# Narrower near-bias window in the score geometry of the differential-attention phase

A Trainium2 kernel in Tile, reviewed for correctness before it was run.

## The reference

~~~python
import math
import jax, jax.numpy as jnp
from jax import lax
import numpy as np
D_MODEL = 1024
BATCH = 1
SEQ = 1024
DEPTH = 2
DEC_BATCH = 1
DEC_SEQ = 64
PAST_LEN = 256
CHUNK = 64
Q_BLOCK = 128
H_G = 4
DV_G = D_MODEL // (2 * H_G)
DK_G = DV_G // 2
GATE_RANK = 16
GATE_NORMALIZER = 16.0
H_D = 4
DH_D = D_MODEL // (4 * H_D)
NUM_BUCKETS = 32
MAX_DISTANCE = 128
D_FF = 2816
CONV_W = 3
EPS = 1e-6
PROJ_SPLITS = (H_G * DK_G, H_G * DK_G, H_G * DV_G, H_G * DV_G, GATE_RANK,
               H_D * 2 * DH_D, H_D * 2 * DH_D, H_D * 2 * DH_D)
D_PROJ = sum(PROJ_SPLITS)
MIX_WIDTH = H_G * DV_G + H_D * 2 * DH_D
kernel_name = "hybrid_gla_diffattn_streaming_step"
def rms_norm(x, w):
    xf = x.astype(jnp.float32)
    y = xf * lax.rsqrt(jnp.mean(xf * xf, axis=-1, keepdims=True) + EPS)
    return (y * w.astype(jnp.float32)).astype(x.dtype)
def lambda_init(layer):
    return 0.8 - 0.6 * math.exp(-0.3 * layer)
def t5_bias(qpos, kpos, table):
    rel = kpos[None, :] - qpos[:, None]
    nb = NUM_BUCKETS // 2
    max_exact = nb // 2
    ret = (rel > 0).astype(jnp.int32) * nb
    n = jnp.abs(rel)
    nf = jnp.maximum(n, 1).astype(jnp.float32)
    large = max_exact + (jnp.log(nf / max_exact) / math.log(MAX_DISTANCE / max_exact)
                         * (nb - max_exact)).astype(jnp.int32)
    large = jnp.minimum(large, nb - 1)
    bucket = ret + jnp.where(n < max_exact, n, large)
    return jnp.transpose(table[bucket].astype(jnp.float32), (2, 0, 1))
def gla_chunked(q, k, v, log_a, s0):
    B, T, H, _ = q.shape
    DV = v.shape[-1]
    C = min(CHUNK, T)
    N = T // C
    def blocks(t):
        return t.reshape(B, N, C, H, t.shape[-1]).transpose(1, 0, 3, 2, 4)
    q, k, v, log_a = blocks(q), blocks(k), blocks(v), blocks(log_a)
    G = jnp.cumsum(log_a, axis=-2)
    G_last = G[..., -1:, :]
    q_dec = q * jnp.exp(G)
    k_inv = k * jnp.exp(-G)
    k_end = k * jnp.exp(G_last - G)
    causal = jnp.tril(jnp.ones((C, C), dtype=bool))
    A = jnp.where(causal, jnp.einsum('nbhid,nbhjd->nbhij', q_dec, k_inv), 0.0)
    o_intra = jnp.einsum('nbhij,nbhjv->nbhiv', A, v)
    upd = jnp.einsum('nbhjd,nbhjv->nbhdv', k_end, v)
    decay = jnp.exp(G_last[..., 0, :])
    def step(S, inp):
        dec, u, qd = inp
        o = jnp.einsum('bhid,bhdv->bhiv', qd, S)
        return dec[..., None] * S + u, o
    s_final, o_inter = lax.scan(step, s0, (decay, upd, q_dec))
    o = (o_intra + o_inter).transpose(1, 0, 3, 2, 4).reshape(B, T, H, DV)
    return o, s_final
def diff_attention(q, k, v, pos0, lam, table):
    B, H, T, _, DH = q.shape
    K = k.shape[2]
    QB = min(Q_BLOCK, T)
    nblk = T // QB
    scale = DH ** -0.5
    kpos = jnp.arange(K, dtype=jnp.int32)
    qb_all = q.reshape(B, H, nblk, QB, 2, DH).transpose(2, 0, 1, 3, 4, 5)
    starts = pos0 + jnp.arange(nblk, dtype=jnp.int32) * QB
    def one(args):
        qb, start = args
        qpos = start + jnp.arange(QB, dtype=jnp.int32)
        mask = (kpos // CHUNK)[None, :] <= (qpos // CHUNK)[:, None]
        bias = t5_bias(qpos, kpos, table)
        s = jnp.einsum('bhqmd,bhkmd->mbhqk', qb, k) * scale + bias
        s = jnp.where(mask, s, -jnp.inf)
        p = jax.nn.softmax(s, axis=-1)
        a = p[0] - lam * p[1]
        return jnp.einsum('bhqk,bhkv->bhqv', a, v)
    out = lax.map(one, (qb_all, starts))
    return out.transpose(1, 2, 0, 3, 4).reshape(B, H, T, 2 * DH)
def trunk_layer(x, layer, past_k, past_v, gla_state, conv_state, t5_table,
                w_in, w_gate_up, b_gate_up, gla_norm, lam_params, diff_norm, w_out,
                ln_mix_pre, ln_mix_post, ln_ffn_pre, ln_ffn_post,
                w_ffn_up, conv_w, conv_b, w_ffn_down):
    f32 = jnp.float32
    B, T, _ = x.shape
    pos0 = past_k.shape[2]
    h = rms_norm(x, ln_mix_pre)
    proj = h @ w_in
    idx = np.cumsum(PROJ_SPLITS)[:-1].tolist()
    qg, kg, vg, rg, gd, qd, kd, vd = jnp.split(proj, idx, axis=-1)
    qg = qg.reshape(B, T, H_G, DK_G).astype(f32) * DK_G ** -0.5
    kg = kg.reshape(B, T, H_G, DK_G).astype(f32)
    vg = vg.reshape(B, T, H_G, DV_G).astype(f32)
    log_a = jax.nn.log_sigmoid((gd @ w_gate_up + b_gate_up).astype(f32)) / GATE_NORMALIZER
    log_a = log_a.reshape(B, T, H_G, DK_G)
    og, gla_new = gla_chunked(qg, kg, vg, log_a, gla_state.astype(f32))
    og = rms_norm(og, gla_norm).reshape(B, T, H_G * DV_G) * jax.nn.silu(rg.astype(f32))
    qd = qd.reshape(B, T, H_D, 2, DH_D).transpose(0, 2, 1, 3, 4).astype(f32)
    kd = kd.reshape(B, T, H_D, 2 * DH_D).transpose(0, 2, 1, 3)
    vd = vd.reshape(B, T, H_D, 2 * DH_D).transpose(0, 2, 1, 3)
    k_all = jnp.concatenate([past_k.astype(kd.dtype), kd], axis=2).astype(f32)
    k_all = k_all.reshape(B, H_D, pos0 + T, 2, DH_D)
    v_all = jnp.concatenate([past_v.astype(vd.dtype), vd], axis=2).astype(f32)
    lp = lam_params.astype(f32)
    lam_0 = lambda_init(layer)
    lam = jnp.exp(jnp.sum(lp[0] * lp[1])) - jnp.exp(jnp.sum(lp[2] * lp[3])) + lam_0
    od = diff_attention(qd, k_all, v_all, pos0, lam, t5_table)
    od = rms_norm(od, diff_norm) * (1.0 - lam_0)
    od = od.transpose(0, 2, 1, 3).reshape(B, T, H_D * 2 * DH_D)
    mix = jnp.concatenate([og, od], axis=-1).astype(x.dtype) @ w_out
    x = x + rms_norm(mix, ln_mix_post)
    h = rms_norm(x, ln_ffn_pre)
    up = h @ w_ffn_up
    ext = jnp.concatenate([conv_state.astype(up.dtype), up], axis=1)
    c = conv_b
    for i in range(CONV_W):
        c = c + conv_w[i] * ext[:, i:i + T]
    g, u = jnp.split(c, 2, axis=-1)
    y = jax.nn.gelu(g, approximate=True) * u
    x = x + rms_norm(y @ w_ffn_down, ln_ffn_post)
    return (x, kd, vd, gla_new.astype(gla_state.dtype), ext[:, -(CONV_W - 1):])
def setup_inputs(seed: int = 0) -> dict:
    key = jax.random.key(seed)
    ks = jax.random.split(key, 24)
    nrm = lambda k, shape, s=1.0: jax.random.normal(k, shape, jnp.float32) * s
    F2 = 2 * D_FF
    return {
        "x_prompt": nrm(ks[0], (BATCH, SEQ, D_MODEL)),
        "x_sample": nrm(ks[1], (DEC_BATCH, DEC_SEQ, D_MODEL)),
        "cache_k": nrm(ks[2], (DEPTH, DEC_BATCH, H_D, PAST_LEN, 2 * DH_D)),
        "cache_v": nrm(ks[3], (DEPTH, DEC_BATCH, H_D, PAST_LEN, 2 * DH_D)),
        "state_gla": nrm(ks[4], (DEPTH, DEC_BATCH, H_G, DK_G, DV_G)),
        "state_conv": nrm(ks[5], (DEPTH, DEC_BATCH, CONV_W - 1, F2)),
        "t5_table": nrm(ks[6], (NUM_BUCKETS, H_D), 0.5),
        "w_in": nrm(ks[7], (DEPTH, D_MODEL, D_PROJ), D_MODEL ** -0.5),
        "w_gate_up": nrm(ks[8], (DEPTH, GATE_RANK, H_G * DK_G), GATE_RANK ** -0.5),
        "b_gate_up": nrm(ks[9], (DEPTH, H_G * DK_G), 0.1),
        "gla_norm": 1.0 + nrm(ks[10], (DEPTH, DV_G), 0.02),
        "lam_params": nrm(ks[11], (DEPTH, 4, DH_D), 0.1),
        "diff_norm": 1.0 + nrm(ks[12], (DEPTH, 2 * DH_D), 0.02),
        "w_out": nrm(ks[13], (DEPTH, MIX_WIDTH, D_MODEL), MIX_WIDTH ** -0.5),
        "ln_mix_pre": 1.0 + nrm(ks[14], (DEPTH, D_MODEL), 0.02),
        "ln_mix_post": 1.0 + nrm(ks[15], (DEPTH, D_MODEL), 0.02),
        "ln_ffn_pre": 1.0 + nrm(ks[16], (DEPTH, D_MODEL), 0.02),
        "ln_ffn_post": 1.0 + nrm(ks[17], (DEPTH, D_MODEL), 0.02),
        "w_ffn_up": nrm(ks[18], (DEPTH, D_MODEL, F2), D_MODEL ** -0.5),
        "conv_w": nrm(ks[19], (DEPTH, CONV_W, F2), CONV_W ** -0.5),
        "conv_b": nrm(ks[20], (DEPTH, F2), 0.01),
        "w_ffn_down": nrm(ks[21], (DEPTH, D_FF, D_MODEL), D_FF ** -0.5),
    }
def reference(x_prompt, x_sample, cache_k, cache_v, state_gla, state_conv, t5_table,
              w_in, w_gate_up, b_gate_up, gla_norm, lam_params, diff_norm, w_out,
              ln_mix_pre, ln_mix_post, ln_ffn_pre, ln_ffn_post,
              w_ffn_up, conv_w, conv_b, w_ffn_down):
    dt = x_prompt.dtype
    def layer_weights(l):
        return (t5_table, w_in[l], w_gate_up[l], b_gate_up[l], gla_norm[l], lam_params[l],
                diff_norm[l], w_out[l], ln_mix_pre[l], ln_mix_post[l], ln_ffn_pre[l],
                ln_ffn_post[l], w_ffn_up[l], conv_w[l], conv_b[l], w_ffn_down[l])
    y = x_prompt
    kp, vp, gp, cp = [], [], [], []
    for l in range(DEPTH):
        empty_k = jnp.zeros((BATCH, H_D, 0, 2 * DH_D), dt)
        zero_s = jnp.zeros((BATCH, H_G, DK_G, DV_G), jnp.float32)
        zero_c = jnp.zeros((BATCH, CONV_W - 1, 2 * D_FF), dt)
        y, k_new, v_new, s_new, c_new = trunk_layer(y, l, empty_k, empty_k, zero_s, zero_c,
                                                   *layer_weights(l))
        kp.append(k_new); vp.append(v_new); gp.append(s_new); cp.append(c_new)
    y_prompt = y
    y = x_sample
    ksm, vsm, gsm, csm = [], [], [], []
    for l in range(DEPTH):
        y, k_new, v_new, s_new, c_new = trunk_layer(y, l, cache_k[l], cache_v[l], state_gla[l],
                                                   state_conv[l], *layer_weights(l))
        ksm.append(k_new); vsm.append(v_new); gsm.append(s_new); csm.append(c_new)
    y_sample = y
    return (y_prompt, y_sample,
            jnp.stack(kp), jnp.stack(vp), jnp.stack(gp), jnp.stack(cp),
            jnp.stack(ksm), jnp.stack(vsm), jnp.stack(gsm), jnp.stack(csm))
_drawn_inputs = setup_inputs
def setup_inputs(seed=0):
    import zlib
    import numpy as np
    out = dict(_drawn_inputs(seed))
    spreads = {}
    factors = {'gla_norm': 3.712, 'diff_norm': 3.032, 'ln_ffn_post': 3.202, 'conv_b': 4.112}
    for name, (base, spread) in spreads.items():
        noise = np.random.default_rng([zlib.crc32(name.encode()), seed]).standard_normal(out[name].shape)
        drawn = base * np.exp(spread * noise) if base else spread * noise
        out[name] = __import__('jax').numpy.asarray(drawn.astype(out[name].dtype))
    for name, factor in factors.items():
        out[name] = (out[name] * factor).astype(out[name].dtype)
    return out
~~~

## The kernel before

This version passed the check below.

Parts that the change does not touch are left out, as marked.

~~~python
import math
from collections import deque
from contextlib import ExitStack
import concourse.bass as bass
import concourse.tile as tile
from concourse import mybir
from concourse.masks import make_identity
from concourse._compat import with_exitstack
F32 = mybir.dt.float32
F32R = mybir.dt.float32r
U8 = mybir.dt.uint8
AF = mybir.ActivationFunctionType
ALU = mybir.AluOpType
AX = mybir.AxisListType
D = 1024
SEQ = 1024
DEC = 64
PAST = 256
T = SEQ + DEC
DEPTH = 2
FF = 2816
F2 = 2 * FF
NF = FF // 128
EPS = 1e-6
GROUPS = ((0, 384), (384, 384), (768, 320))
WSLOT = 1088
O_QG, O_KG, O_VG, O_RG, O_GD, O_QD, O_KD, O_VD = 0, 256, 512, 1024, 1536, 1552, 2064, 2576
NK = SEQ + PAST + DEC
BIG = 1.0e30
NC = 4
HT = T // 2
Q = HT // 2
NP = 7 * (NF - NC)
SKIPS = (0, 1)
CHUNKS = ((0, 4), (4, 8), (8, 12), (12, 15), (15, 18))
# ... lines 36 to 43 left out
def hybrid_kernel(ctx: ExitStack, tc: tile.TileContext,
# ... lines 45 to 51 left out
    sb = ctx.enter_context(tc.tile_pool(name="sb", bufs=1))
    pp = ctx.enter_context(tc.tile_pool(name="pp", bufs=1, space=bass.MemoryType.PSUM))
    dr = ctx.enter_context(tc.tile_pool(name="dr", bufs=1, space=bass.MemoryType.DRAM))
    ctx.enter_context(tc.manual_schedule())
    XH = sb.tile([128, 8, T], F32R, name="XH")
    XL = sb.tile([128, 8, T], F32R, name="XL")
    MH = sb.tile([128, 4, T], F32R, name="MH")
    ML = sb.tile([128, 4, T], F32R, name="ML")
    WH = sb.tile([128, 4 * WSLOT], F32R, name="WH")
    WL = sb.tile([128, 4 * WSLOT], F32R, name="WL")
    RAW = sb.tile([128, 2 * WSLOT], F32, name="RAW")
    ACC = sb.tile([128, 8 * T], F32, name="ACC")
    IDR = sb.tile([128, 128], F32R, name="IDR")
    IDN = sb.tile([128, 128], F32, name="IDN")
    RB = sb.tile([128, T], F32, name="RB")
    SQ = sb.tile([128, T], F32, name="SQ")
    TMP = sb.tile([128, 3088], F32, name="TMP")
    OGT = sb.tile([128, 768], F32, name="OGT")
    MSK = sb.tile([128, 2, 128], U8, name="MSK")
    VC = sb.tile([128, DEPTH, 300], F32, name="VC")
    CO = sb.tile([128, 2, 2, 44], F32, name="CO")
    HALO = sb.tile([128, 8, 2], F32, name="HALO")
    ONE = sb.tile([128, 1], F32, name="ONE")
    EPC = sb.tile([128, 1], F32, name="EPC")
    NEGH = sb.tile([128, 4], F32, name="NEGH")
    RS = sb.tile([128, 9], F32, name="RS")
    SML = sb.tile([128, 64], F32, name="SML")
    LAM = sb.tile([128, DEPTH], F32, name="LAM")
    PS = pp.tile([128, 8, 512], F32, name="PS")
    XS = dr.tile([128, 8, T], F32, name="XS")
    QSd = dr.tile([4, 2, 128, T], F32, name="QSd")
    KSd = dr.tile([4, 2, 128, NK], F32, name="KSd")
    VSd = dr.tile([T, 512], F32, name="VSd")
    BNR = dr.tile([4, 129 * 383], F32, name="BNR")
    BND = dr.tile([4, 128, 512], F32, name="BND")
    YD = dr.tile([NF, 128, T], F32, name="YD")
# ... lines 88 to 110 left out
    V = Vector()
# ... lines 112 to 207 left out
    def fetch(n):
        while st["dma"] <= min(n, len(units) - 1):
            u = st["dma"]
            units[u][0](RAW[:, (u % 2) * WSLOT:(u % 2 + 1) * WSLOT])
# ... lines 212 to 236 left out
    def want(n):
        n = min(n, len(units) - 1)
        while st["prep"] <= n:
            u = st["prep"]
# ... lines 241 to 247 left out
    PASSES = ((0, 0), (0, 1), (1, 0))
# ... lines 249 to 311 left out
    for l in range(DEPTH):
        L = {}
        W = w_in[l]
# ... lines 315 to 494 left out
    XST = ACC[:, 0:4096].rearrange("p (r c) -> p r c", r=4)
    XWT = ACC[:, 4096:6144].rearrange("p (r c) -> p r c", r=2)
    XTT = ACC[:, 6144:8192].rearrange("p (r c) -> p r c", r=2)
# ... lines 498 to 555 left out
    def lam_cols():
        ORW = TMP[0:1, 2562:2690]
# ... lines 558 to 577 left out
    TB = sb.tile([128, 128], F32, name="TB")
# ... lines 579 to 586 left out
    E = [ACC[:, i * T:(i + 1) * T] for i in range(3)]
    GV = ACC[:, 3264:5568].rearrange("p (t c) -> p t c", t=9)
    GR = ACC[:, 5568:7872].rearrange("p (t c) -> p t c", t=9)
    SR = ACC[:, 7872:8384].rearrange("p (r c) -> p r c", r=4)
    KE = ACC[:, 8384:8640].rearrange("p (r c) -> p r c", r=2)
    GDT = SQ
    T32 = TMP[:, 0:768].rearrange("p (r c) -> p r c", r=2)
    KOUT = TMP[:, 768:1152]
    ASB = TMP[:, 1152:1664].rearrange("p (r h c) -> p r h c", r=2, h=2)
    VEV = TMP[:, 1664:2176].rearrange("p (r c) -> p r c", r=2)
    SPB = TMP[:, 1664:2432]
    OG = OGT.rearrange("p (r c) -> p r c", r=3)
    GDS = TMP[:, 3072:3088]
    WGU = TMP[0:16, 2720:2848]
    SST = TMP[:, 2720:2848]
    SQJ = TMP[:, 2848:2976]
    DECC = TMP[:, 2976:2993]
    GL = TMP[:, 2993:3010]
    def gate(l, p):
        nc.sync.dma_start(WGU, w_gate_up[l, :, p * 128:(p + 1) * 128])
        bg = VC[:, l, 296 + p:297 + p]
        for g in range(3):
# ... lines 609 to 612 left out
            act(e[0], PS[:, b, :n], AF.Abs, bias=bg)
            V.tensor_scalar(e[1], PS[:, b, :n], bg, 0.0, ALU.add, ALU.min)
            act(e[0], e[0], AF.Exp, scale=-1.0)
            yield 1.5
# ... lines 617 to 698 left out
            ms = SML[r, 8 + 2 * (t % 4):10 + 2 * (t % 4)]
            V.tensor_scalar(ms, ms, 1.0 / 128, EPS, ALU.mult, ALU.add)
            nc.gpsimd.tensor_tensor(ms, ms, NEGH[r, 0:2], ALU.pow)
        def v2c(t):
            r = slice(0, 128) if t < 8 else slice(64, 128)
            ms = SML[r, 8 + 2 * (t % 4):10 + 2 * (t % 4)]
            for h in range(2):
                o = OG[r, t % 3, h * 128:(h + 1) * 128]
                V.tensor_scalar(o, o, ms[:, h:h + 1], None, ALU.mult)
        def s3(t):
            for h in range(2):
                hc = slice(h * 128, (h + 1) * 128)
                if t < 8:
                    flip(PS[:, 3, 128 + h * 128:256 + h * 128], OG[:, t % 3, hc], IDN)
                else:
                    flip(PS[:, 3, 128 + h * 128:192 + h * 128], OG[64:, t % 3, hc], IDN[64:, 64:])
        def v3(t):
            t0, n = (t * 128, 128) if t < 8 else (SEQ, 64)
            src = PS[:, 3, 128:384].rearrange("p (h c) -> p h c", h=2)[:, :, :n]
            hi = MH[:, 2 * p:2 * p + 2, t0:t0 + n]
            gn = VC[:, l, 298:299]
            act(hi, src, AF.Copy, scale=gn)
            V.scalar_tensor_tensor(ML[:, 2 * p:2 * p + 2, t0:t0 + n], src, gn, f(hi), ALU.mult, ALU.subtract)
        stages = ((v1, 2), (s0, 0), (s1, 1), (v2c, 5), (s2, 2), (v2b, 4), (s3, 6), (v2, 3), (v3, 6), (v0, 0))
        for i in range(9 + 6):
            for fn, lag in stages:
                if 0 <= i - lag < 9:
                    fn(i - lag)
            done.add(("gla", l, p, i))
            yield 3.1
    def ev_vg(l, p, t):
        def ev(b):
            act(GV[:, t], PS[:, b, 0:256], AF.Copy, scale=RS[:, t:t + 1])
            if p == 0:
                act(GDS, PS[:, b, 256:272], AF.Copy, scale=RS[:, t:t + 1])
        return ev
    def gd_t(t):
        b = 7
        r0, n, t0 = (0, 128, t * 128) if t < 8 else (64, 64, SEQ)
        flip(PS[0:16, b, 0:n], GDS[r0:], IDN[r0:, r0:])
        act(GDT[0:16, t0:t0 + n], PS[0:16, b, 0:n], AF.Copy)
    def ev_rg(t):
        def ev(b):
            act(GR[:, t], PS[:, b, 0:256], AF.Copy, scale=RS[:, t:t + 1])
        return ev
    def ev_kg(g):
        t0, n = GROUPS[g]
        def ev(b):
            for i in (1, 2):
                e = E[i][:, t0:t0 + n]
                V.tensor_tensor(e, PS[:, b, :n], e, ALU.mult)
        return ev
    def ev_qg(g):
        t0, n = GROUPS[g]
        def ev(b):
            e = E[0][:, t0:t0 + n]
            V.scalar_tensor_tensor(e, PS[:, b, :n], 0.125, e, ALU.mult, ALU.mult)
        return ev
    def late_buf():
        st["spill"] += 1
        r = (L["wo"][1][1] % 2) * WSLOT
        return (SPB if st["spill"] % 2 else RAW[:, r:r + 768]).bitcast(F32R)
    def split_out(src, n, pieces, late=False):
        buf = late_buf() if late else spill_buf()
        sp = buf[:, 0:2 * n].rearrange("p (a c) -> p a c", a=2)
        act(sp[:, 0], src, AF.Copy)
        V.tensor_tensor(sp[:, 1], src, f(sp[:, 0]), ALU.subtract)
        for a, w, d in pieces:
            nc.gpsimd.dma_start(d.rearrange("a p c -> p a c"), f(sp[:, :, a:a + w]))
    def next_t32(n):
        st["t32"] += 1
        return T32[:, st["t32"] % 2, :n]
    def ev_qd(l, h, g):
        t0, n = GROUPS[g]
        def ev(b):
            x = next_t32(n)
            V.scalar_tensor_tensor(x, PS[:, b, :n], -0.125, RB[:, t0:t0 + n], ALU.mult, ALU.mult)
            split_out(x, n, [(0, n, QSd[h, :, :, t0:t0 + n])], h == 3)
        return ev
    def ev_kd(l, h, g):
        t0, n = GROUPS[g]
        def ev(b):
            x = next_t32(n)
            V.tensor_tensor(x, PS[:, b, :n], RB[:, t0:t0 + n], ALU.mult)
            cols = [(0, n, t0)] if g < 2 else [(0, 256, t0), (256, 64, SEQ + PAST)]
            split_out(x, n, [(a, w, KSd[h, :, :, c:c + w]) for a, w, c in cols], h == 3)
            def kout():
                b2 = bank()
                for j in range(3):
                    w = 64 if 3 * g + j == 8 else 128
                    flip(PS[:w, b2, j * 128:(j + 1) * 128], x[:, j * 128:j * 128 + w], IDN)
                if g < 2:
                    act(KOUT, PS[:, b2, 0:384], AF.Copy)
                    nc.scalar.dma_start(k_prompt[l, 0, h, t0:t0 + 384].rearrange("(a p) c -> p a c", p=128),
                                      KOUT.rearrange("p (a c) -> p a c", a=3))
                else:
                    act(KOUT[:, 0:256], PS[:, b2, 0:256], AF.Copy)
                    act(KOUT[0:64, 256:384], PS[0:64, b2, 256:384], AF.Copy)
                    nc.gpsimd.dma_start(k_prompt[l, 0, h, t0:t0 + 256].rearrange("(a p) c -> p a c", p=128),
                                      KOUT[:, 0:256].rearrange("p (a c) -> p a c", a=2))
                    nc.gpsimd.dma_start(k_sample[l, 0, h], KOUT[0:64, 256:384])
            later.append(kout)
        return ev
    later = []
    def run_later(keep=0):
        n = st.get("later", 0) if keep else len(later)
        for _ in range(n):
            later.pop(0)()
        st["later"] = len(later)
    def cache_prep(l):
        c = TMP[:, 1664:2176].rearrange("p (h a c) -> p h a c", h=2, a=2)
        def load(h):
            nc.sync.dma_start(c[:, h % 2], cache_k[l, 0, h].rearrange("(a p) c -> p a c", p=128))
        load(0)
        load(1)
        yield 3.5
        for h in range(4):
            for a in range(2):
                flip(PS[:, 6, a * 128:(a + 1) * 128], c[:, h % 2, a], IDN)
            if h < 2:
                load(h + 2)
            split_out(PS[:, 6, 0:256], 256, [(0, 256, KSd[h, :, :, SEQ:SEQ + PAST])])
            yield 2.0
    def ev_vd(l, s, t):
        def ev(b):
            x = VEV[:, t % 2]
            act(x, PS[:, b, 0:256], AF.Copy, scale=RS[:, t:t + 1])
            x3 = x.rearrange("p (h c) -> p h c", h=2)
            if t < 8:
                nc.sync.dma_start(v_prompt[l, 0, 2 * s:2 * s + 2, t * 128:(t + 1) * 128].rearrange("h t c -> t h c"), x3)
                nc.sync.dma_start(VSd[t * 128:(t + 1) * 128, s * 256:(s + 1) * 256], x)
            else:
                nc.sync.dma_start(v_sample[l, 0, 2 * s:2 * s + 2].rearrange("h t c -> t h c"), x3[64:])
                nc.sync.dma_start(VSd[SEQ:T, s * 256:(s + 1) * 256], x[64:])
        return ev
    xhf = XH.rearrange("p k t -> p (k t)")
    def stacks(l, h):
        if h % 2 == 0:
            s0, s1, s2 = [((lay[l]["base"] + i) % 4) * WSLOT for i in range(3)]
            a, c = WH[:, s2:s2 + 2 * WSLOT], WL[:, s2:s2 + 2 * WSLOT]
            q = [a[:, 0:T], a[:, T:2 * T]]
            o = PAST + DEC
            e = WL[:, s1:s1 + 2 * o]
            kh = [(c[:, 0:SEQ], c[:, SEQ:NK]), (WL[:, s0:s0 + SEQ], e[:, 0:o])]
            kl = [(WH[:, s0:s0 + SEQ], c[:, NK:NK + o]), (WH[:, s1:s1 + SEQ], e[:, o:2 * o])]
            bn = c[:, NK + o:NK + o + 512]
        else:
            a = xhf
            q = [a[:, 0:T], a[:, T:2 * T]]
            o = 2 * T
            two = lambda i: (a[:, o + i * NK:o + i * NK + SEQ], a[:, o + i * NK + SEQ:o + (i + 1) * NK])
            kh = [two(0), two(1)]
            kl = [two(2), two(3)]
            bn = a[:, o + 4 * NK:o + 4 * NK + 512]
        return q, kh, kl, bn
    def kcols(k, k0, n):
        return k[0][:, k0:k0 + n] if k0 < SEQ else k[1][:, k0 - SEQ:k0 - SEQ + n]
    VB = ACC[:, 0:2816].rearrange("p (r t c) -> p r t c", r=2, t=11)
    P0 = ACC[:, 2816:5888].rearrange("p (r c) -> p r c", r=3)
    P1 = ACC[:, 5888:7936].rearrange("p (r c) -> p r c", r=2)
    AT = TMP[:, 0:2048].rearrange("p (r c) -> p r c", r=2)
    OD = TMP[:, 2048:2560].rearrange("p (r c) -> p r c", r=4)
    OSQ = TMP[:, 2560:2688]
    def load_q(l, h):
        q, kh, kl, bn = stacks(l, h)
        nc.sync.dma_start(f(bn), BND[h])
        for m in range(2):
            for hl in range(2):
                nc.sync.dma_start(f(q[m][64 * hl:64 * hl + 64]), QSd[h, hl, 64 * m:64 * m + 64])
    def load_k(l, h, which, parts=(1, 0)):
        q, kh, kl, bn = stacks(l, h)
        for m, hl in which:
            for p in parts:
                c0, c1 = ((0, SEQ), (SEQ, NK))[p]
                for half in range(2):
                    nc.sync.dma_start(f((kh, kl)[hl][m][p][64 * half:64 * half + 64]),
                                      KSd[h, hl, 64 * m:64 * m + 64, c0:c1])
    def load_v(l, h):
        v = VB[:, h % 2]
        nc.sync.dma_start(v[:, 0:8], VSd[0:SEQ, h * 128:(h + 1) * 128].rearrange("(t p) c -> p t c", p=128))
        nc.sync.dma_start(v[0:64, 8], VSd[SEQ:T, h * 128:(h + 1) * 128])
        nc.sync.dma_start(v[:, 9:11], cache_v[l, 0, h].rearrange("(t p) c -> p t c", p=128))
    def load_head(l, h):
        load_q(l, h)
        load_k(l, h, ((0, 0), (0, 1), (1, 0), (1, 1)))
        load_v(l, h)
    C_STEPS = (0, 1, 1, 1, 1)
    PERMS = ((8, 2, 3, 4, 6, 5, 7, 1, 0),) * 3 + ((2, 1, 0, 4, 6, 5, 7, 3, 8),)
    WANTS = (27, 27)
    def phase_b(l, wo, head_hook, after=lambda: None):
        items = [(h, i) for h in range(4) for i in PERMS[h]]
        half = []
        for h, i in items:
            small_k = i < 4 or i == 8
            half.append(sum(1 for x in half if x is not None) % 2 ^ 1 if small_k else None)
        def geom(j):
            h, i = items[j]
            if i == 8:
                return 64, 320, SEQ, 0, [(0, SEQ, 128, None), (128, SEQ + 128, 192, 0)]
            K = (i + 1) * 128
            w = min(256, K)
            far = K - w
            n0 = far if far <= 256 else min(512, far - (256 if far > 512 else 0))
            base = 512 - n0 if far > 256 else 0
            pieces = [(base, 0, n0, None)] if far else []
            if far > n0:
                pieces.append((512, n0, far - n0, None))
            pieces.append((base + far, far, w, 256 - w))
            return 128, K, i * 128, base, pieces
        def sview(j, m):
            rows, K, q0, base, pieces = geom(j)
            o = m * 1024 + base + 512 * (half[j] or 0)
            return psf[:rows, o:o + K]
        def S(j, m):
            h, i = items[j]
            rows, K, q0, base, pieces = geom(j)
            q, kh, kl, bn = stacks(l, h)
            lq = q[m][:, q0:q0 + rows]
            for c0, k0, n, bc in pieces:
                c0 += m * 1024 + 512 * (half[j] or 0)
                o = psf[:rows, c0:c0 + n]
                mm(o, lq, kcols(kh[m], k0, n), start=True, stop=False)
                mm(o, lq, kcols(kl[m], k0, n), start=False, stop=bc is None)
                if bc is not None:
                    mm(o, IDR[:, :rows], bn[:, bc:bc + n], start=False, stop=False)
                    mm(o, IDR[:, :rows], bn[:, 256 + bc:256 + bc + n], start=False, stop=True)
        def small(j, a, n=1):
            o = 16 + (j % 6) * 8 + a
            return SML[:geom(j)[0], o:o + n]
        def MIN(j, m):
            V.tensor_reduce(small(j, m), sview(j, m), AX.X, ALU.min)
        def EXP(j, m):
            rows, K = geom(j)[:2]
            dst = (P0[:rows, j % 3, :K], P1[:rows, j % 2, :K])[m]
            act(dst, sview(j, m), AF.Exp, bias=small(j, m), scale=-1.0, accum_out=small(j, 2 + m))
        def C1(j):
            V.reciprocal(small(j, 4, 2), small(j, 2, 2))
        def C2(j):
            V.tensor_scalar(small(j, 6), small(j, 2), small(j, 5), LAM[:geom(j)[0], l:l + 1], ALU.mult, ALU.mult)
        def C3(j):
            rows, K = geom(j)[:2]
            p0 = P0[:rows, j % 3, :K]
            V.scalar_tensor_tensor(p0, P1[:rows, j % 2, :K], small(j, 6), p0, ALU.mult, ALU.add)
        def TR(j):
            rows, K = geom(j)[:2]
            for k0 in range(0, K, 128):
                w = min(128, K - k0)
                flip(PS[:w, 4 + (half[j] or k0 // 512), k0 % 512:k0 % 512 + rows], P0[:rows, j % 3, k0:k0 + w], IDN[:rows, :rows])
        def EV(j):
            rows, K = geom(j)[:2]
            for k0 in range(0, K, 512):
                n = min(512, K - k0)
                b = 4 + (half[j] or k0 // 512)
                if rows == 128:
                    act(AT[:, j % 2, k0:k0 + n], PS[:, b, :n], AF.Copy)
                else:
                    for kb in range(0, n, 128):
                        w = min(128, n - kb)
                        act(AT[:w, j % 2, k0 + kb:k0 + kb + rows], PS[:w, b, kb:kb + rows], AF.Copy)
        def PV(j):
            h, i = items[j]
            rows, K = geom(j)[:2]
            b = 6 + j % 2
            vt = (9, 10, 8) if i == 8 else tuple(range(8))
            nb = (K + 127) // 128
            for kb in range(nb):
                w = min(128, K - kb * 128)
                mm(PS[:rows, b, 0:128], AT[:w, j % 2, kb * 128:kb * 128 + rows], VB[:w, h % 2, vt[kb]],
                   start=kb == 0, stop=kb == nb - 1)
        def O1(j):
            rows = geom(j)[0]
            act(OD[:rows, j % 4], PS[:rows, 6 + j % 2, 0:128], AF.Copy, scale=small(j, 4))
        def O2(j):
            rows = geom(j)[0]
            act(OSQ[:rows], OD[:rows, j % 4], AF.Square, accum_out=small(j, 7))
        def O3(j):
            rows = geom(j)[0]
            o = OD[:rows, j % 4]
            ms = small(j, 7)
            nc.gpsimd.tensor_scalar(ms, ms, 1.0 / 128, EPS, ALU.mult, ALU.add)
            nc.gpsimd.tensor_tensor(ms, ms, NEGH[:rows, 0:1], ALU.pow)
            nc.gpsimd.tensor_scalar(o, o, ms, 1.0, ALU.mult, ALU.mult)
        def OT(j):
            rows = geom(j)[0]
            flip(PS[:, 6 + j % 2, 128:128 + rows], OD[:rows, j % 4], IDN[:rows, :rows])
        def oh(j):
            rows, K, q0 = geom(j)[:3]
            return (items[j][0], slice(q0, q0 + rows), PS[:, 6 + j % 2, 128:128 + rows], VC[:, l, 299:300])
        def OHH(j):
            h, q, src, dn = oh(j)
            act(XL[:, h, q], src, AF.Copy, scale=dn)
        def OHL(j):
            h, q, src, dn = oh(j)
            V.scalar_tensor_tensor(XL[:, 4 + h, q], src, dn, f(XL[:, h, q]), ALU.mult, ALU.subtract)
        N = len(items)
        order = (("S0", 0), ("EXP1", 1), ("TR", 2), ("O1", 3), ("MIN0", 0), ("S1", 0), ("OT", 5), ("EV", 2), ("C1", 1), ("EXP0", 0),
                 ("O3", 4), ("O2", 3), ("C2", 1), ("PV", 2), ("MIN1", 0), ("C3", 1), ("OHH", 5), ("OHL", 5))
        stage = {"S0": (S, 0), "S1": (S, 1), "MIN0": (MIN, 0), "MIN1": (MIN, 1), "EXP0": (EXP, 0), "EXP1": (EXP, 1),
                 "C1": (C1,), "C2": (C2,), "C3": (C3,), "TR": (TR,), "EV": (EV,), "PV": (PV,), "O1": (O1,), "O2": (O2,),
                 "O3": (O3,), "OT": (OT,), "OHH": (OHH,), "OHL": (OHL,)}
        hl = dict(order)["PV"]
        for s in range(N + max(lag for _, lag in order)):
            for name, lag in order:
                if 0 <= s - lag < N:
                    fn, *a = stage[name]
                    fn(s - lag, *a)
            if hl <= s < N + hl and (s - hl) % 9 == 8:
                head_hook(items[s - hl][0])
            for i in range(2):
                if s - hl == WANTS[i] - 1:
                    want(wo[i])
            if s >= N:
                after()
    EX = TMP[:, 0:772].rearrange("p (r c) -> p r c", r=2)
    def wo_rhs(k, hl, t0, n):
        if k < 4:
            return (MH, ML)[hl][:, k, t0:t0 + n]
        return XL[:, (k - 4) + 4 * hl, t0:t0 + n]
    def sq_flush():
        if st.get("sq"):
            sq, j = st.pop("sq")
            V.tensor_tensor(sq, sq, j, ALU.add)
    def sq_add(src, g, first):
        t0, n = GROUPS[g]
        sq = SQ[:, t0:t0 + n]
        if first:
            act(sq, src, AF.Square)
        else:
            st["sqi"] = st.get("sqi", 0) + 1
            j = EX[:, st["sqi"] % 2, :n]
            act(j, src, AF.Square)
        sq_flush()
        if not first:
            st["sq"] = (sq, j)
    def ev_wo(m, g, first, last):
        t0, n = GROUPS[g]
        def ev(b):
            act(accv[:, m, t0:t0 + n], PS[:, b, :n], AF.Copy)
            sq_add(PS[:, b, :n], g, first)
            if last:
                sq_flush()
        return ev
    CV = TMP[:, 772:2316].rearrange("p (r c) -> p r c", r=4)
    fl = {"q": [], "n": 0}
    def ffn_step(l, new):
        q = fl["q"]
        q.insert(0, new)
        mid = q[1] if len(q) > 1 else None
        del q[3:]
        tail = []
        if new is not None:
            b, j, s, g = new["b"], new["j"], new["s"], new["g"]
            t0, n = GROUPS[g]
            u = j + s * NF
            fl["n"] += 1
            e = EX[:, fl["n"] % 2]
            hal = HALO[:, 2 * (j % 4) + s]
            if g == 0:
                V.memset(e[:, 0:2], 0.0)
            else:
                V.tensor_copy(e[:, 0:2], hal)
            if g < 2:
                act(e[:, 2:2 + n], PS[:, b, :n], AF.Copy)
                tail.append((hal, e[:, n:n + 2]))
                w = n
            else:
                V.tensor_copy(e[:, 258:260], VC[:, l, 176 + u:176 + u + 45:44])
                act(e[:, 2:258], PS[:, b, :256], AF.Copy)
                act(e[:, 260:324], PS[:, b, 256:320], AF.Copy)
                tail.append((CO[:, 0, :, u], e[:, 256:258]))
                tail.append((CO[:, 1, :, u], e[:, 322:324]))
                w = 322
            c = CV[:, fl["n"] % 4, 0:w]
            act(c, e[:, 0:w], AF.Identity, bias=cb(l, u), scale=cw(l, 0, u))
            new.update(e=e, c=c, w=w, u=u, t0=t0, n=n)
        if mid is not None:
            e, c, w, u = mid["e"], mid["c"], mid["w"], mid["u"]
            V.scalar_tensor_tensor(c, e[:, 1:1 + w], cw(l, 1, u), c, ALU.mult, ALU.add)
        for a in tail:
            V.tensor_copy(*a)
        if mid is not None:
            V.scalar_tensor_tensor(c, e[:, 2:2 + w], cw(l, 2, u), c, ALU.mult, ALU.add)
            if mid["s"] == 0:
                act(c, c, AF.Gelu_apprx_tanh)
            else:
                y, n, g = q[2]["c"], mid["n"], mid["g"]
                if g < 2:
                    V.tensor_tensor(y[:, :n], y[:, :n], c, ALU.mult)
                else:
                    V.tensor_tensor(y[:, :256], y[:, :256], c[:, :256], ALU.mult)
                    V.tensor_tensor(y[:, 256:320], y[:, 258:322], c[:, 258:322], ALU.mult)
                nc.gpsimd.dma_start(YD[mid["j"], :, mid["t0"]:mid["t0"] + n], y[:, :n])
    def fresh(l):
        for k in range(4):
            b11, b12 = accv[:, k, :HT], accv[:, k, HT:]
            b21, b22 = accv[:, k + 4, :HT], accv[:, k + 4, HT:]
            V.tensor_tensor(b11, b12, b11, ALU.subtract)
            act(MH[:, k, :HT], b11, AF.Copy)
            yield
            V.tensor_tensor(b12, b22, b12, ALU.subtract)
            V.tensor_tensor(b22, b22, b11, ALU.subtract)
# ... lines 1100 to 1117 left out
    SG = [accv[:, 0:4, i * 128:(i + 1) * 128] for i in range(4)]
    EB = (ACC[:, 4340:5432], ACC[:, 5432:6524])
    CB = (ACC[:, 6524:7614], ACC[:, 7614:8704])
# ... lines 1121 to 1123 left out
    class Blocks:
# ... lines 1125 to 1167 left out
        def rhs(self, i, k, hl, s):
            X, M = (XH, XL)[hl], (MH, ML)[hl]
# ... lines 1170 to 1316 left out
    START = "l12f013fw2110w223b05w4bw0bbww4363vb5b5744b65668b7bV7b7b88b8bsb"
# ... lines 1318 to 1323 left out
    for l in range(DEPTH):
        L = lay[l]
# ... lines 1326 to 1342 left out
        def kq_step(g, i):
            kq_block(("kd", "qd")[i % 2], i // 2, g)
            yield
            if l and g == 0:
                want(first + min(i + 2, 5))
            if g == 0 and i == 5 and l == 0:
                beside(lam_cols(), idle)
# ... lines 1350 to 1639 left out
_INS = ['x_prompt', 'x_sample', 'cache_k', 'cache_v', 'state_gla', 'state_conv', 't5_table', 'w_in', 'w_gate_up', 'b_gate_up', 'gla_norm', 'lam_params', 'diff_norm', 'w_out', 'ln_mix_pre', 'ln_mix_post', 'ln_ffn_pre', 'ln_ffn_post', 'w_ffn_up', 'conv_w', 'conv_b', 'w_ffn_down']
_OUTS = [((1, 1024, 1024), 'float32'), ((1, 64, 1024), 'float32'),
# ... lines 1642 to 1645 left out
def kernel(**inputs):
# ... lines 1647 to 1653 left out
    for name in _INS:
        a = _np.ascontiguousarray(inputs[name])
        arrays[f"in_{name}_dram"] = a
        args.append(nc.dram_tensor(f"in_{name}_dram", a.shape, _mybir.dt.from_np(a.dtype), kind="ExternalInput").ap())
    for i, (shape, dtype) in enumerate(_OUTS):
        dt = _mybir.dt.from_np(_np.dtype(dtype))
        args.append(nc.dram_tensor(f"out_{i}_dram", shape, dt, kind="ExternalOutput").ap())
# ... lines 1661 to 1665 left out
~~~

## The change

The attention phase splits each query block's keys into a far part, where the relative bias is constant, and a near part that gets a bias matmul. T5 buckets saturate at a distance of 91, so a 256-key near window is wider than needed. `geom` derives the far pieces, PSUM offsets and bias slice from the new width.

~~~diff
--- before.py
+++ after.py
@@ -895,9 +895,9 @@
             h, i = items[j]
             if i == 8:
                 return 64, 320, SEQ, 0, [(0, SEQ, 128, None), (128, SEQ + 128, 192, 0)]
             K = (i + 1) * 128
-            w = min(256, K)
+            w = K if K <= 256 else 224
             far = K - w
             n0 = far if far <= 256 else min(512, far - (256 if far > 512 else 0))
             base = 512 - n0 if far > 256 else 0
             pieces = [(base, 0, n0, None)] if far else []
~~~

## The check

The check is the build for the chip, then a run in the instruction-level simulator with its race detector on. The run must end, and the outputs must be finite and agree with the reference within bounds. The ways it can end:

A. it passes
B. a data race: two accesses to the same memory (SBUF, PSUM or DRAM) that nothing orders, a PSUM bank conflict among them
C. a semaphore race: a wait that different increments can meet, or an increment or clear that is not ordered with a wait and can change what the wait sees
D. deadlock or hang: instructions wait on each other for ever, whether the build finds the cycle, the simulator stops, or the run times out
E. NaN or inf turns up in an output or on the way
F. wrong values: finite, but they differ from the reference by more than the check allows
G. a read of memory that was never written or still holds another tile's data, or an access out of bounds
H. the build refuses the kernel: no space, an operand or instruction that the hardware rules do not allow, or a check of the builder such as low-precision accumulation
I. the chip stops the program with an error

## The review, before the run

**Bias mathematics: safe.** With w = 224 the last far key is q0−97, so the smallest far distance is 97. Bucket 15 begins at 91: 8·ln(91/8)/ln 16 ≈ 7.02. `256 - w` = 32 selects bias columns 32..255 and, in the low half, 288..511. These match keys q0−96..q0+127.

**Piece layout for each K (base; pieces as PSUM columns):**
- K=384: far 160, base 0; 0..159 and 160..383. One bank, safe.
- K=640: far 416, base 96; 96..511 and 512..735. Safe.
- K=768: far 544, n0 288, base 224; 224..511, 512..767, 768..991. Safe.
- K=896: far 672, n0 416, base 96; ends at 991. Safe.
- K=1024: far 800, n0 512; 0..511, 512..799, 800..1023. Safe.
- K=512: far was 256 and is now 288, so `far <= 256` fails. n0 = 288 and base = 224, giving 224..511 and 512..735. **It now needs two banks.**

No matmul output crosses a bank, so the build should accept all of them.

**The K=512 item is still a one-bank item elsewhere.** `small_k = i < 4 or i == 8` gives i=3 a `half`, and S adds `512 * (half[j] or 0)`. Counting small items through `PERMS`, i=3 gets half 1, 0, 1, 1 for heads 0 to 3. With half 1:
- m=0 occupies 736..1023 and 1024..1247, spilling into bank 2, which belongs to m=1.
- m=1 occupies 1760..2047 and 2048..2271, spilling into bank 4, which belongs to TR.

**Who is overwritten, in the `order` list:**
- Heads 0 and 2: `S0(s)` for i=3 runs before `EXP1(s-1)` for i=2 (half 0), which reads 1024..1407. Columns 1024..1247 already hold i=3 scores, so 224 of 384 entries of P1 are wrong.
- Head 3: the item before i=3 is i=7, whose m=1 scores are in 1024..2047. They are damaged in the same way.
- Head 3, bank 4: at s=34, `TR(32)` (i=5, half None) writes banks 4 and 5. Then `S1(34)` writes bank 4 columns 0..223, and only afterwards does `EV(32)` copy bank 4 into AT.
- Head 1 has half 0, and its spill lands only on scores already consumed.

**Magnitude in head 3.** S holds negated scores (MIN, then exp with scale −1), so masked keys must be large and positive; `BIG = 1.0e30` fits, although the line that applies it is not shown. Masked bias columns 192..255 on rows 0..63 land in bank 4 columns 160..223. EV therefore puts about 1e30 into AT[0:64, 160:224].

PV sums 64 such terms times V, about 1e31 and still finite. O1 scales by 1/sum, leaving roughly 1e29 or more. O2 then runs `act(OSQ[:rows], ..., AF.Square, accum_out=small(j, 7))`. Its square is about 1e58 or more, beyond fp32's 3.4e38, so OSQ and the sum become inf.

O3 then raises inf to −0.5, gets 0, and zeroes those rows. The final outputs could therefore be finite and wrong. Whether inf or a mismatch is reported first depends on whether the simulator stops on a non-finite intermediate.

**Ordering: safe.** All of this goes through the one tile PS, and Tile derives dependencies and bank serialisation from program order. The overwrites are ordered, so no race report is expected. There are no hand-written semaphores here, and no dependency runs backwards, so no hang.

**Uninitialised and out-of-bounds: safe.** `sview` uses the same base and half as S, so it reads only written columns. The highest column is 2271 of 4096.

**SBUF: safe.** P0, P1, AT and VB are indexed by K and j, which have not changed.

**Least trusted place:** `base = 512 - n0 if far > 256 else 0` for K=512 together with `small_k`.

Chances: A 2%, B 2%, C 0%, D 1%, E 48%, F 44%, G 1%, H 1%, I 1%.

Forecast: E

## The result

The version produced NaN or inf.

~~~text
NonfiniteError: dt.float32@TMP_77_set+2048:[[3088, 128], [1, 128]]_acted has 8192 nonfinite elements, 50%
~~~

## The repair

A later version passed the same check. Against the failing version:

~~~diff
--- before.py
+++ after.py
@@ -892,20 +892,20 @@
             small_k = i < 4 or i == 8
             half.append(sum(1 for x in half if x is not None) % 2 ^ 1 if small_k else None)
         def geom(j):
             h, i = items[j]
             if i == 8:
                 return 64, 320, SEQ, 0, [(0, SEQ, 128, None), (128, SEQ + 128, 192, 0)]
             K = (i + 1) * 128
             w = K if K <= 256 else 224
             far = K - w
-            n0 = far if far <= 256 else min(512, far - (256 if far > 512 else 0))
-            base = 512 - n0 if far > 256 else 0
+            n0 = far if far <= 288 else min(512, far - (256 if far > 512 else 0))
+            base = 512 - n0 if far > 288 else 0
             pieces = [(base, 0, n0, None)] if far else []
             if far > n0:
                 pieces.append((512, n0, far - n0, None))
             pieces.append((base + far, far, w, 256 - w))
             return 128, K, i * 128, base, pieces
         def sview(j, m):
             rows, K, q0, base, pieces = geom(j)
             o = m * 1024 + base + 512 * (half[j] or 0)
             return psf[:rows, o:o + K]
~~~

## Why

**The fault.** The new line is `w = K if K <= 256 else 224`. It moves the 512-key item (i=3) from far = 256 to far = 288. Two facts elsewhere hold only while that item fits one bank: `small_k = i < 4 or i == 8` gives it a `half`, and S and `sview` add `512 * (half[j] or 0)`. The unchanged line `base = 512 - n0 if far > 256 else 0` now takes its other branch. With n0 = 288, base becomes 224, so 512 score columns straddle two banks.

**Where it lands.** In head 3, `PERMS` is `(2, 1, 0, 4, 6, 5, 7, 3, 8)`, so items 27 to 35 hold these i values in order: j=32 is i=5 and j=34 is i=3. Eighteen earlier small items give j=34 half 1. Its m=1 scores occupy 1760..2047 and 2048..2271. The second run is columns 0..223 of bank 4.

**Order of events.**
- At s=34 the `order` tuple runs TR, then S1, then EV.
- `TR(32)` writes i=5's transposed weights to banks 4 and 5.
- `S1(34)` then overwrites bank 4 columns 0..223.
- `EV(32)` copies bank 4 to AT.

All of these touch one tile, whose accesses Tile orders as they are written, so no race is expected.

**The arithmetic.** i=3 covers queries 384..511, and its spilled columns are keys 288..511. Queries on partitions 0..63 belong to chunk 6, and keys 448..511 belong to chunk 7. Those keys are masked and sit in columns 160..223.

In AT those columns are key block 1, query columns 32..95. PV therefore gives 64 query rows sums of 64 terms of about 1e30 times V, which is still finite. `O1` multiplies by the reciprocal of a sum of at most 768 terms no larger than 1, so the rows stay enormous. `O2` squares them, far past fp32's limit of about 3.4e38.

**The message.** `OD[:rows, j % 4]` with 32 % 4 = 0 is `TMP[:, 2048:2176]`, which matches `+2048` and `[[3088, 128], [1, 128]]`. Sixty-four rows of 128 values are 8192 elements, half of 16384, which matches `8192 nonfinite elements, 50%`.

**Other damage.** `S0` of i=3 also overwrites columns 1024..1247 before the previous item's `EXP1` reads them, in heads 0, 2 and 3. Those values appear to stay finite. Without the stop they would be wrong values (not run).

**The repair.** `base = 512 - n0 if far > 288 else 0` gives base 0 for far = 288. The pieces are then 0..287 and 288..511, one bank again. This cures the overwrites and does not merely silence the check.

The far values for K above 256 are 160, 288, 416, 544, 672 and 800, and the two thresholds differ only at 288. The `n0` line yields 288 before and after, so it changes no value and only keeps the two tests alike. The `w` line stays, so the 224-key window itself was sound.

**Not settled.** The line that applies `BIG` is left out. The text does not say whether `_acted` names O2's squared input or O1's output. The slot and the count fit the same item either way.

## On a chip

It would do harm on a chip as well: by the code's own addresses and order, i=3's scores replace another item's weights in bank 4 and another item's scores before they are read, so the attention output would be wrong. This rests on the code; nothing was run on a chip. Whether the chip would report the overflow is not shown, and O3's power (-0.5 by the name `NEGH`; the line that fills it is left out) could turn an infinite sum into zeros and hide it.

## The review in hindsight

The review found the fault and forecast the right letter. The deciding step was refusing to stop at "No matmul output crosses a bank". It recomputed base for every K above 256, found "**It now needs two banks.**" for K=512, and set that against `small_k` and `half`.

It then walked the `order` list and found TR, S1, EV in head 3. It also followed the magnitude to "OSQ and the sum become inf" instead of settling for wrong scores, and that separates E from F.

Its 48 to 44 split came from not knowing whether an intermediate non-finite value stops the run, and the printed result answers that. It could have gone one step further: AT columns 160..223 are query rows 32..95, and j=32 uses OD slot 0. That predicts the 8192 elements and the +2048 offset exactly.

## What to carry to other kernels

When a width or split point changes, recompute every derived layout for each loop value, and look hardest at the value that sat exactly on an old threshold, as far = 256 did here. Then find every other place that classifies the same items by a separate test, such as a one-bank flag, and check that both still agree. Dependencies ordered by program order do not protect data from a write at the wrong address, so follow the overwritten columns to their reader. Carry mask constants such as 1e30 through any later square, because a finite wrong value can overflow there.
